# A change to a kernel

A Trainium2 kernel in raw Bass. Each change is traced through the code before it is run; then its result is given, and at the end why.

## The inputs

From the reference program:

~~~python
D_MODEL = 1024
BATCH = 1
SEQ = 1024
DEPTH = 1
GLA_HEADS = 4
GLA_DK = 64
GLA_DV = 128
GLA_RANK = 16
GLA_GATE_TEMP = 16.0
GLA_CHUNK = 64
GLA_WIDTH = GLA_HEADS * GLA_DV
DIFF_HEADS = 4
DIFF_DH = 64
DIFF_DV = 2 * DIFF_DH
DIFF_WIDTH = DIFF_HEADS * DIFF_DV
Q_BLOCK = 128
MIX_WIDTH = GLA_WIDTH + DIFF_WIDTH
REL_BUCKETS = 32
REL_MAX_DIST = 128
D_FF = 2816
CONV_WIDTH = 3
N_MOD = 6
EPS = 1e-6
IN_SIZES = (
    GLA_HEADS * GLA_DK,
    GLA_HEADS * GLA_DK,
    GLA_WIDTH,
    GLA_WIDTH,
    GLA_RANK,
    GLA_RANK,
    DIFF_HEADS * 2 * DIFF_DH,
    DIFF_HEADS * 2 * DIFF_DH,
    DIFF_WIDTH,
)
IN_TOTAL = sum(IN_SIZES)
_first_inputs = first_inputs
_narrow_inputs = first_inputs
DEPTH_2 = 2
GRID_W = 64
CTX_LEN = 256
MIX_WIDTH_2 = D_MODEL
S5_WIDTH = (3 * MIX_WIDTH_2) // 4
FNET_WIDTH = MIX_WIDTH_2 - S5_WIDTH
S5_H = 16
S5_GROUPS = S5_WIDTH // S5_H
S5_P = 64
FNET_GROUPS = 4
FNET_GW = FNET_WIDTH // FNET_GROUPS
POOL_WIDTH = MIX_WIDTH_2 // 2
CONV_K = 3
def setup_inputs(seed=0):
    out = dict(first_inputs(seed))
    for name, value in second_inputs(seed + 1).items():
        if name != "x":
            out[name + "_2"] = value
    return out
def setup_inputs(seed=0):
    import zlib
    import numpy as np
    out = dict(_drawn_inputs(seed))
    spreads = {}
    factors = {'diff_lambda_q1': 30.656,
     'diff_lambda_q2': 8.0,
     'ctx_2': 64.0,
     'c_ctx_2': 64.0,
     'norm_g_2': 8.0,
     'ada_b_2': 3.869,
     's5_lam_re_2': 64.0,
     's5_lam_im_2': 37.728,
     's5_log_step_2': 58.92,
     's5_b_re_2': 49.072,
     's5_b_im_2': 43.24,
     's5_c_re_2': 53.624,
     's5_c_im_2': 50.536,
     's5_d_2': 7.824,
     's5_glu_w_2': 2.905,
     's5_glu_b_2': 42.532,
     'pool_scale_2': 41.186,
     'final_g_2': 8.005}
    for name, (base, spread) in spreads.items():
        noise = np.random.default_rng([zlib.crc32(name.encode()), seed]).standard_normal(out[name].shape)
        drawn = base * np.exp(spread * noise) if base else spread * noise
        out[name] = __import__('jax').numpy.asarray(drawn.astype(out[name].dtype))
    for name, factor in factors.items():
        out[name] = (out[name] * factor).astype(out[name].dtype)
    return out
~~~

## The kernel

This version passes the check below. Parts that the changes do not touch are left out, as marked.

~~~python
import numpy as np
import concourse.bass as bass
from concourse import mybir
from contextlib import ExitStack
F32 = mybir.dt.float32
F32R = mybir.dt.float32r
ACT = mybir.ActivationFunctionType
ALU = mybir.AluOpType
P = 128
D = 1024
L = 1024
KD = D // P
# ... lines 13 to 63 left out
def in_pairs(engine, n, body, after_first=lambda: None):
# ... lines 65 to 83 left out
    def __init__(self, nc, ctx):
        self.staged = [ctx.enter_context(nc.sbuf_tensor(f"w_staged{s}", [P, D], F32)) for s in range(2)]
        self.hi = [ctx.enter_context(nc.sbuf_tensor(f"w_hi{s}", [P, D], F32R)) for s in range(2)]
        self.lo = [ctx.enter_context(nc.sbuf_tensor(f"w_lo{s}", [P, D], F32R)) for s in range(2)]
        self.loaded = [ctx.enter_context(nc.semaphore(f"w_loaded{s}")) for s in range(2)]
        self.hi_ready = ctx.enter_context(nc.semaphore("w_hi_ready"))
        self.split = ctx.enter_context(nc.semaphore("w_split"))
        self.done = ctx.enter_context(nc.semaphore("strip_done"))
        self.evacuated = ctx.enter_context(nc.semaphore("strip_evacuated"))
        self.loads = [0, 0]
        self.ready = 0
        self.late = False
        self.strips = 0
        self.taken = 0
def project(nc, st, name, weights, n, kb, rhs_hi, rhs_lo, tokens, evacuator, evacuate, store=None, before=(), beside=None, stats=None,
            after=None, ahead=(), tail=None, late=False):
    base, loads, taken, ready = st.strips, tuple(st.loads), st.taken, st.ready
# ... lines 101 to 270 left out
    st.ready = len(ahead)
    st.late = late
    st.loads = [loads[0] + 16 * ((n + 1) // 2), loads[1] + 16 * (n // 2)]
def odd_mixer(nc, g, st, rhs_hi, rhs_lo, odd, proj, before, ahead):
    S = 4
# ... lines 276 to 281 left out
    base, loads, taken = st.strips, tuple(st.loads), st.taken
    room = odd[:, 0:S, :].rearrange("p a t -> p (a t)")
# ... lines 284 to 290 left out
        loaded = ctx.enter_context(nc.semaphore("pool_loaded"))
# ... lines 292 to 432 left out
    st.ready = len(ahead)
    st.late = True
    st.taken += FIRST_Z
    st.loads = [loads[0] + 16 * (n // 2), loads[1] + 16 * (n // 2)]
class Store:
    def __init__(self, nc, ctx, name, tokens, to, back=None):
        self.places = [ctx.enter_context(nc.sbuf_tensor(f"{name}_place{s}", [P, tokens], F32)) for s in range(2)]
        self.stored = [ctx.enter_context(nc.semaphore(f"{name}_stored{s}")) for s in range(2)]
        self.to, self.back = to, back
class Norms:
    def __init__(self, nc, ctx):
# ... lines 444 to 448 left out
        self.inverted = ctx.enter_context(nc.semaphore("norm_inverted"))
# ... lines 450 to 452 left out
        self.hi_ready = ctx.enter_context(nc.semaphore("norm_hi_ready"))
        self.split = ctx.enter_context(nc.semaphore("norm_split"))
# ... lines 455 to 472 left out
    def sync(self, sp):
        pass
# ... lines 475 to 482 left out
class InverseRms(Part):
    def __init__(self, nc, g, nm, ctx, name, x, kb, tokens, rstd=None, psum=None, squares=None, acc=None, cols=None, halved=False):
# ... lines 485 to 487 left out
        if squares is None:
            self.sq = [ctx.enter_context(nc.sbuf_tensor(f"sq_{name}{s}", [P, tokens], F32))[:, :] for s in range(2)]
        self.acc = acc
        if acc is None:
            self.acc = ctx.enter_context(nc.sbuf_tensor(f"acc_{name}", [P, tokens], F32))[:, :]
        self.rstd, self.in_sbuf, self.placed0 = rstd, rstd is not None, nm.n_placed
        nm.n_placed += self.in_sbuf
        if cols is None:
            cols = ctx.enter_context(nc.sbuf_tensor(f"rms_cols_{name}", [P, whole_lines(tokens // P)], F32))[:, 0:tokens // P]
        self.cols = cols
        if psum is None:
            psum = ctx.enter_context(nc.psum_tensor(f"ps_{name}", [P, -(-tokens // BANK) * BANK], F32))
# ... lines 500 to 582 left out
    def __init__(self, nc, g, nm, ctx, name, x, kb, weight, scale, shift, hi, lo, rstd, t, halved=False):
        self.nc, self.g, self.nm, self.x, self.kb, self.t, self.rstd = nc, g, nm, x, kb, t, rstd
        self.gain = ctx.enter_context(nc.sbuf_tensor(f"gain_{name}", [P, whole_lines(kb)], F32))[:, 0:kb]
        self.weight, self.scale, self.shift, self.hi, self.lo = weight, scale, shift, hi, lo
        self.split0, self.gain0, self.scaled0 = nm.n_split, nm.n_gains, nm.n_scaled
        self.half0, self.halved = nm.n_half_split, halved
        nm.n_half_split += halved
        nm.n_split += kb
        nm.n_gains += 1
        nm.n_scaled += kb
# ... lines 593 to 629 left out
    def __init__(self, nc, g, nm, ctx, name, x, kb, tokens, psum, squares, cols=None):
        super().__init__(nc, g, nm, ctx, name, x, kb, tokens, None, psum, squares, squares[0], cols)
        nm.n_strips, nm.n_added = self.strips0, self.added0
        self.squared = ctx.enter_context(nc.semaphore(f"squared_{name}"))
        self.counted = ctx.enter_context(nc.semaphore(f"counted_{name}"))
# ... lines 635 to 645 left out
    def __init__(self, nc, g, nm, ctx, name, x, kb, weight, scale, shift, hi, lo, rms, t, summed=False, inverted=False, also=None):
        self.nm, self.rms, self.summed, self.inverted, self.also = nm, rms, summed, inverted, also
        self.split = ScaleSplit(nc, g, nm, ctx, name, x, kb, weight, scale, shift, hi, lo, rms.rstd, t, rms.halved)
        self.kb, self.split0, self.half0 = kb, self.split.split0, self.split.half0
# ... lines 650 to 672 left out
    def __init__(self, nc, nm, x, kb, hi, lo):
        self.nc, self.nm, self.x, self.kb, self.hi, self.lo = nc, nm, x, kb, hi, lo
        self.split0 = nm.n_split
        nm.n_split += kb
# ... lines 677 to 689 left out
    def __init__(self, x, dram, loaded, scalar_reads=False):
        self.x, self.dram, self.loaded, self.scalar_reads = x, dram, loaded, scalar_reads
    def sync(self, sp):
        sp.dma_start(self.x, self.dram.rearrange("(k p) t -> p k t", p=P)).then_inc(self.loaded, 16)
# ... lines 694 to 722 left out
NPAR = sum(a * b for _, (a, b) in PAR_SIZES)
# ... lines 724 to 738 left out
        self.nc, self.g, self.f, self.par = nc, g, f, par
# ... lines 740 to 745 left out
        self.loaded = ctx.enter_context(nc.semaphore("s5_par_in_loaded"))
        self.by_dve = ctx.enter_context(nc.semaphore("s5_by_dve"))
        self.by_act = ctx.enter_context(nc.semaphore("s5_by_act"))
        self.by_pool = ctx.enter_context(nc.semaphore("s5_par_by_pool"))
# ... lines 750 to 762 left out
    def sync(self, sp):
        for to, name in ((self.b_in, "s5_b"), (self.par[:, 2 * GROUPS * SH:4 * GROUPS * SH], "s5_c")):
            sp.dma_start(to, self.g.dram[name]).then_inc(self.loaded, 16)
# ... lines 766 to 869 left out
        v, out, by_pool = self.nc.gpsimd, self.out, self.by_pool
# ... lines 871 to 876 left out
        for rows, ahead in ((lower, True), (upper, False)):
# ... lines 878 to 886 left out
        v, out, by_pool = self.nc.gpsimd, self.out, self.by_pool
# ... lines 888 to 893 left out
        to, x, y, op = (("bb_re", b_re, b_im, ALU.subtract), ("bb_im", b_im, b_re, ALU.add))[half]
# ... lines 895 to 1011 left out
def projections(nc, g, st, x_in, qk, fwd, mixed, kst_tok, decay, norm, hi, lo, cond, image_stored):
# ... lines 1013 to 1020 left out
    FIRST = 4
# ... lines 1022 to 1024 left out
    base, loads = st.strips, tuple(st.loads)
# ... lines 1026 to 1033 left out
    with ExitStack() as ctx:
# ... lines 1035 to 1048 left out
        stored = g.early("v_stored")
# ... lines 1050 to 1290 left out
    st.ready = 0
    st.loads = [loads[0] + 16 * ((n + 1) // 2), loads[1] + 16 * (n // 2)]
def gla_mixer(nc, g, mixed, kd, vtok, qk, fwd, kst_tok, decay, states):
# ... lines 1294 to 1297 left out
    with ExitStack() as ctx:
# ... lines 1299 to 1312 left out
        done = g.early("gla_done")
# ... lines 1314 to 1369 left out
        def _(pe):
# ... lines 1371 to 1410 left out
            def turn(b):
                pe.wait_ge(scaled, b + 1)
                for j in range(2):
                    for h in range(2):
                        last = nc.tensor.transpose(ps_o[b % 2][:, h, j * P:(j + 1) * P], o_n[b % 2][:, h, j, :], ident)
                last.then_inc(turned, 1)
# ... lines 1417 to 1433 left out
        def _(dve):
            def chain(i, r):
# ... lines 1436 to 1440 left out
                before, chunk = order[r - 1], order[r]
# ... lines 1442 to 1497 left out
class BiasLine:
    def __init__(self, nc, g, ctx, onehot, line):
        self.nc, self.g, self.onehot, self.line = nc, g, onehot, line
        self.table = ctx.enter_context(nc.sbuf_tensor("rel_table", [BUCKETS, HEADS], F32))
        self.loaded = g.early("bias_loaded")
        self.looked_up = g.early("bias_looked_up")
        self.copied = g.early("bias_copied")
        self.stored = g.early("bias_line_stored")
    def load(self, act):
        act.dma_start(self.table[:, :], self.g.dram["rel_table"]).then_inc(self.loaded, 16)
        act.dma_start(self.onehot, self.g.dram["onehot"]).then_inc(self.loaded, 16)
# ... lines 1509 to 1517 left out
    def store(self, act):
        act.wait_ge(self.copied, LINE // BANK)
        act.dma_start(self.g.dram["line"], self.line).then_inc(self.stored, 16)
# ... lines 1521 to 1524 left out
def diff_lambda(nc, g, lam, ctx):
# ... lines 1526 to 1528 left out
    loaded = g.early("lambda_loaded")
    by_dve = g.early("lambda_by_dve")
    by_act = g.early("lambda_by_act")
    def load(act):
        act.dma_start(rows[:, :, :].rearrange("p a d -> p (a d)"), g.dram["lambda"].to_broadcast([P, 4 * DK])).then_inc(loaded, 16)
# ... lines 1534 to 1548 left out
class Positions(Part):
    def __init__(self, nc, g, ctx, room):
        self.nc, self.g = nc, g
        self.row, self.part, self.step = room[:, 0, :].bitcast(mybir.dt.int32), room[:, 1, :].bitcast(mybir.dt.int32), room[:, 2:4, :]
        self.loaded = g.early("pos_loaded")
        self.by_dve = g.early("pos_by_dve")
    def sync(self, sp):
        sp.dma_start(self.row, self.g.dram["positions"]).then_inc(self.loaded, 16)
    def vector(self, dve):
        v, part, by_dve = self.nc.vector, self.part, self.by_dve
        high, low = self.step[:, 0, 0:L - 1], self.step[:, 1, 0:L - 1]
# ... lines 1560 to 1575 left out
def general_bias(nc, g, image_stored):
# ... lines 1577 to 1579 left out
    with ExitStack() as ctx:
# ... lines 1581 to 1588 left out
        loaded = g.early("general_loaded")
        prepared = g.early("general_prepared")
        by_dve = g.early("general_by_dve")
        stored = g.early("general_stored")
# ... lines 1593 to 1645 left out
def diff_attention(nc, g, st, mixed, kd, vtok, lam, image_stored):
    N = HEADS * TT
    base, loads = st.strips, tuple(st.loads)
    with ExitStack() as ctx:
# ... lines 1650 to 1656 left out
        top, low, total, inv = (tile(f"att_{n}", [P, N, 2]) for n in ("top", "low", "total", "inv"))
# ... lines 1658 to 1710 left out
        def _(pe):
# ... lines 1712 to 1723 left out
            def turn(n):
                pe.wait_ge(joined, n + 1)
                if n:
                    pe.wait_ge(copied, n)
                for k in range(TT):
                    last = nc.tensor.transpose(ps_t[:, k, :], a[n % 2][:, k * P:(k + 1) * P], ident)
                last.then_inc(turned, 1)
# ... lines 1731 to 1834 left out
    st.ready = 2
class ChunksBack:
    def __init__(self, nc, g, ctx, u, norm, spilled, most, last):
        self.nc, self.g, self.u, self.norm, self.spilled, self.most, self.last = nc, g, u, norm, spilled, most, last
    def load(self, sp, i):
        if i == 0:
            sp.wait_ge(self.spilled, 16)
            sp.wait_ge(self.norm.nm.scaled, self.norm.split.scaled0 + KD)
        n = P // SH
        rows = self.g.dram["u"][i * P:(i + 1) * P, :, :]
        for j in range(CT):
            sp.dma_start(self.u[j * SH:(j + 1) * SH, i * n:(i + 1) * n, :], rows[:, j, :].rearrange("(g h) c -> h g c", h=SH)).then_inc(self.most if i < K5 - 1 else self.last, 16)
# ... lines 1847 to 1850 left out
class StepMatrices:
    N = GROUPS // MB
    OPS = 12
    def __init__(self, nc, g, ctx, room, par):
# ... lines 1855 to 1857 left out
        self.of = par_views(par)
# ... lines 1859 to 1863 left out
        self.by_pool = ctx.enter_context(nc.semaphore("s5_by_pool"))
        self.turned = ctx.enter_context(nc.semaphore("s5_turned"))
        self.tapped = ctx.enter_context(nc.semaphore("s5_tapped"))
# ... lines 1867 to 1888 left out
    def all_stored(self, sp):
        sp.wait_ge(self.cp_stored, 16 * self.N)
        sp.wait_ge(self.bt_stored, 16 * self.N)
        sp.wait_ge(self.taps_stored, 16 * CT * self.N)
# ... lines 1893 to 1923 left out
    def turn(self, pe, b, ps):
        pe.wait_ge(self.by_pool, self.OPS * (b + 1))
        for c in range(2):
            for i in range(MB):
                last = self.nc.tensor.transpose(self.turned_view(ps)[:, c, i, :], self.bp[:, c, i].rearrange("p j h -> p (j h)"),
                                                self.g.consts[:, CONST["ident"]:CONST["ident"] + P])
        last.then_inc(self.turned, 1)
# ... lines 1931 to 1958 left out
class SecondAda:
    FIRST = 12
# ... lines 1961 to 1964 left out
    def __init__(self, nc, g, ctx, cond, w):
        self.nc, self.g, self.cond = nc, g, cond
        self.w = w
        self.acc = [ctx.enter_context(nc.sbuf_tensor(f"ada2_acc{s}", [P, 2, BANK], F32)) for s in range(2)]
        self.loaded = [ctx.enter_context(nc.semaphore(f"ada2_loaded{s}")) for s in range(2)]
        self.weighted = ctx.enter_context(nc.semaphore("ada2_weighted"))
        self.summed = ctx.enter_context(nc.semaphore("ada2_summed"))
        self.modulated = ctx.enter_context(nc.semaphore("ada2_modulated"))
# ... lines 1973 to 1978 left out
    def load(self, sp, q):
        if q >= 2:
            sp.wait_ge(self.weighted, self.ops(q - 1))
        sp.dma_start(self.w[q % 2], self.g.dram["w_ada"][self.FIRST + q // 4, :, (q % 4) * self.WIDE:(q % 4 + 1) * self.WIDE]
                     ).then_inc(self.loaded[q % 2], 16)
# ... lines 1984 to 2010 left out
    def modulate(self, dve, p, ps):
        dve.wait_ge(self.summed, p + 1)
        at = 4 * (self.FIRST + p)
# ... lines 2014 to 2020 stand in the diff
    gate_f = g.mod[:, G_F:G_F + KD, 0]
    ONES = g.ones[:, 0:1].to_broadcast([P, D])
# ... lines 2023 to 2028 left out
    def quarters(j):
        return [q for q in range(3 * (j - 1), 3 * j) if 0 <= q < ada.QUARTERS]
    def pieces(j):
        ready = lambda j: ada.finished(min(3 * (j - 1) + 1, ada.QUARTERS) - 1) if j >= 1 else 0
        return range(ready(j - 1), ready(j))
    with ExitStack() as ctx:
        centred = ctx.enter_context(nc.semaphore("ff_centred"))
        silued = ctx.enter_context(nc.semaphore("ff_silued"))
        tapped = ctx.enter_context(nc.semaphore("ff_tapped"))
# ... lines 2038 to 2043 left out
        window = ps_up[0][:, :]
# ... lines 2045 to 2048 left out
        def _(sp):
            ada.load(sp, 0)
            ada.load(sp, 1)
# ... lines 2052 to 2057 stand in the diff
                    mats.store_cp(sp, (i - 7) // 3)
                if i >= 8 and i % 3 == 2 and (i - 8) // 3 < mats.N:
                    mats.store_rest(sp, (i - 8) // 3)
                if i >= 9 and i % 3 == 0 and (i - 9) // 3 < mats.N:
                    mats.store_lags(sp, (i - 9) // 3, range(3, 6))
                if i >= 10 and i % 3 == 1 and (i - 10) // 3 < mats.N:
                    mats.store_lags(sp, (i - 10) // 3, range(6, CT))
                if i == gate_unit(context.SUMS - 1):
# ... lines 2066 to 2071 stand in the diff
            for i in range(2, n + 2):
                pool.wait_ge(st.hi_ready, base + i + 1)
                nc.gpsimd.tensor_tensor(st.lo[i % 2][:, :], st.staged[i % 2][:, :], st.hi[i % 2][:, :].bitcast(F32),
                                        ALU.subtract).then_inc(st.split, 1)
                if i == 2:
                    mats.make_skip(pool)
                b = (i - 2) // 3
                if b < mats.N:
                    if i % 3 == 2:
                        mats.pool_first(pool, b)
                    elif i % 3 == 0:
# ... lines 2083 to 2087 left out
        def _(pe):
# ... lines 2089 to 2104 left out
            def down_rows(j):
                pe.wait_ge(st.split, base + down_unit(j) + 1)
                pe.wait_ge(a_low, j + 1)
                for k in range(KD):
                    if k >= len(ps_dn):
                        pe.wait_ge(added, KD * j + k - len(ps_dn) + 1)
# ... lines 2111 to 2146 left out
            for j in range(1, KF):
# ... lines 2148 to 2164 left out
                if j <= mats.N:
                    pe.wait_ge(tapped, 4 * j + 2)
                    mats.turn(pe, j - 1, window)
                up(val_unit(j), 1, range(4, 6))
                if j <= mats.N:
                    pe.wait_ge(mats.bt_out, j)
                elif len(pieces(j)):
                    pe.wait_ge(tapped, 4 * j + 2)
# ... lines 2173 to 2176 left out
                if j == context.SUMS:
                    pe.wait_ge(tapped, 4 * j + 2)
                    context.sums(pe, window)
                if j == context.APPLY:
                    pe.wait_ge(tapped, 4 * j + 2)
# ... lines 2182 to 2188 left out
        def _(act):
            def high(i):
                act.wait_ge(st.loaded[i % 2], loads[i % 2] + 16 * (i // 2) + 16)
                act.wait_ge(st.done, base + i - 1)
                nc.scalar.copy(st.hi[i % 2][:, :], st.staged[i % 2][:, :]).then_inc(st.hi_ready, 1)
            def centre(j, which, t):
# ... lines 2195 to 2201 left out
                nc.scalar.activation(t[:, :], ps_up[which][:, :], ACT.Identity, scale=tap(1, col),
                                     bias=g.vecs[:, at:at + 1]).then_inc(centred, 1)
            before.scalar(act)
            for j in range(KF):
                centre(j, 0, t_gate)
                if j:
                    high(3 * j + 1)
                if j + 1 < KF:
                    high(3 * j + 2)
                act.wait_ge(tapped, 4 * j + 2)
                nc.scalar.activation(t_gate[:, :], t_gate[:, :], ACT.Silu).then_inc(silued, 1)
# ... lines 2213 to 2218 stand in the diff
                    context.root(act)
                high(3 * j + 3 if j + 1 < KF else n - 1)
                act.wait_ge(merged, j + 1)
                if j >= 2:
                    act.wait_ge(st.done, base + down_unit(j - 2) + 1)
                nc.scalar.copy(a_hi[j % 2][:, :], t_val[:, :]).then_inc(a_high, 1)
            for k in range(KD):
                act.wait_ge(added, KD * (KF - 2) + k + 1)
                into.first.square(act, k)
# ... lines 2228 to 2233 stand in the diff
            def accumulate(j):
                for k in range(KD):
                    if k < KD - 1:
# ... lines 2237 to 2241 left out
                    nc.vector.scalar_tensor_tensor(x[:, k, :], ps_dn[k % len(ps_dn)][:, :], gate_f[:, k:k + 1], x[:, k, :],
                                                   ALU.mult, ALU.add).then_inc(added, 1)
            def taps(j, which, t):
                col = j + which * KF
                dve.wait_ge(centred, 2 * j + which + 1)
                nc.vector.scalar_tensor_tensor(t[:, 1:L], ps_up[which][:, 0:L - 1], tap(0, col), t[:, 1:L],
                                               ALU.mult, ALU.add).then_inc(tapped, 1)
                dve.wait_ge(tapped, 4 * j + 2 * which + 1)
                nc.vector.scalar_tensor_tensor(t[:, 0:L - 1], ps_up[which][:, 1:L], tap(2, col), t[:, 0:L - 1],
                                               ALU.mult, ALU.add).then_inc(tapped, 1)
            before.vector(dve)
            for j in range(KF):
                if 0 < j < KF - 1:
                    accumulate(j - 1)
                taps(j, 0, t_gate)
                for q in quarters(j)[1:]:
                    ada.weigh(dve, q)
                if 1 <= j <= mats.N:
                    mats.take_taps(dve, j - 1, window)
                for p in pieces(j):
                    ada.modulate(dve, p, window)
                if j == context.SUMS:
                    context.mean(dve, window)
                if j == context.APPLY:
                    context.apply(dve, window)
                taps(j, 1, t_val)
                if j == context.SUMS:
                    context.inverse(dve)
                dve.wait_ge(silued, j + 1)
                dve.wait_ge(tapped, 4 * j + 4)
# ... lines 2272 to 2277 stand in the diff
                    context.adds(dve)
            accumulate(KF - 2)
            into.vector(dve)
    st.strips += n
    st.ready = len(ahead)
    st.loads = [loads[0] + 16 * (n // 2), loads[1] + 16 * (n // 2)]
class IntoBlockTwo:
    BY_POOL = KD // 2
    def __init__(self, nc, g, ctx, x, first, second, sq, spilled):
        self.nc, self.g, self.x, self.first, self.second, self.sq, self.spilled = nc, g, x, first, second, sq, spilled
        self.scaled = ctx.enter_context(nc.semaphore("x2_scaled"))
        self.by_pool = ctx.enter_context(nc.semaphore("x2_coded_by_pool"))
        self.by_dve = ctx.enter_context(nc.semaphore("x2_coded_by_dve"))
        self.squared = ctx.enter_context(nc.semaphore("x2_squared"))
        self.pool_added = ctx.enter_context(nc.semaphore("x2_added_by_pool"))
        self.dve_added = ctx.enter_context(nc.semaphore("x2_added_by_dve"))
# ... lines 2294 to 2299 left out
    def coded(self, engine, k):
        if k < self.BY_POOL:
            engine.wait_ge(self.by_pool, k + 1)
        else:
            engine.wait_ge(self.by_dve, k - self.BY_POOL + 1)
# ... lines 2305 to 2351 left out
class ContextNorm:
    SUMS, APPLY = KF - 3, KF - 2
    def __init__(self, nc, g, ctx, xc, room, weight, scale, shift):
        self.nc, self.g, self.xc, self.weight, self.scale, self.shift = nc, g, xc, weight, scale, shift
        self.sq = [r.rearrange("p c n -> p (c n)").rearrange("p (k t) -> p k t", t=LC) for r in room]
        self.cols = ctx.enter_context(nc.sbuf_tensor("context_cols", [P, LC // P], F32))
        self.gain = ctx.enter_context(nc.sbuf_tensor("context_gain", [P, KD], F32))
        self.loaded = ctx.enter_context(nc.semaphore("context_loaded"))
        self.squared = ctx.enter_context(nc.semaphore("context_squared"))
        self.added = ctx.enter_context(nc.semaphore("context_added"))
        self.summed = ctx.enter_context(nc.semaphore("context_summed"))
        self.inverted = ctx.enter_context(nc.semaphore("context_inverted"))
        self.rooted = ctx.enter_context(nc.semaphore("context_rooted"))
        self.spread = ctx.enter_context(nc.semaphore("context_spread"))
        self.scaled = ctx.enter_context(nc.semaphore("context_scaled"))
    def load(self, sp):
        sp.dma_start(self.xc, self.g.dram["ctx"].rearrange("(k p) t -> p k t", p=P)).then_inc(self.loaded, 16)
# ... lines 2369 to 2409 left out
class SplitContext(Part):
    def __init__(self, nc, ctx, xc, hi, lo):
        self.nc, self.xc, self.hi, self.lo = nc, xc, hi, lo
        self.high = ctx.enter_context(nc.semaphore("context_high"))
        self.low = ctx.enter_context(nc.semaphore("context_low"))
# ... lines 2415 to 2426 left out
def scan_and_outputs(nc, g, f, st, u, hist, hi, lo, over_hi, over_lo, back, bt_loaded):
    N, UP = GROUPS // GB, GROUPS // MB
    S = 2
    n = S + KD
    base, loads, taken = st.strips, tuple(st.loads), st.taken
    rhs_hi, rhs_lo = hi[:, :, LC:LS], lo[:, :, LC:LS]
    u_f, free_hi, free_lo = over_hi[:, :, 0:LC], over_hi[:, :, LC:LS], over_lo[:, :, LC:LS]
    low = over_lo[:, :, 0:LC]
    first_room, room = bt_rooms(lo[:, :, 0:LC].bitcast(F32), hi[:, :, 0:LC].bitcast(F32)), bt_rooms(over_lo, over_hi)
# ... lines 2436 to 2465 left out
    def update_matrix(b, c, i):
        at = (c * MB + i) * P
        return (room if b >= slots else first_room)[b % slots][:, at // LC, at % LC:at % LC + P]
# ... lines 2469 to 2471 left out
    with ExitStack() as ctx:
        t1 = ctx.enter_context(nc.sbuf_tensor("s5_t1", [P, 2, GROUPS], F32))
        t2 = ctx.enter_context(nc.sbuf_tensor("s5_t2", [P, 2, GROUPS], F32))
        ps_a = ctx.enter_context(nc.psum_tensor("ps_updates", [P, 2, 2, BANK], F32))
        ps_b = ctx.enter_context(nc.psum_tensor("ps_strips", [P, 2, L], F32))
# ... lines 2477 to 2482 stand in the diff
        stepped = ctx.enter_context(nc.semaphore("s5_stepped"))
        z_stored = [ctx.enter_context(nc.semaphore(f"z_stored{s}")) for s in range(2)]
        cleared = ctx.enter_context(nc.semaphore("fnet_cleared"))
# ... lines 2486 to 2491 left out
        loaded = [ctx.enter_context(nc.semaphore(f"s5_out_loaded{s}")) for s in range(ROOMS)]
        gathered = [ctx.enter_context(nc.semaphore(f"s5_gathered_{d}")) for d in ("fwd", "bwd")]
        done = ctx.enter_context(nc.semaphore("s5_out_done"))
        gelued = ctx.enter_context(nc.semaphore("s5_gelued"))
        stored = [ctx.enter_context(nc.semaphore(f"s5_out_stored{s}")) for s in range(2)]
# ... lines 2497 to 2503 left out
        def _(sp):
            def weights(i, s):
                sp.dma_start(st.staged[s][:, :], g.dram["w_fz"][i]).then_inc(st.loaded[s], 16)
            back.load(sp, K5 - 1)
            for b in range(slots, UP):
                sp.wait_ge(updated, b - (slots - 1))
                load_bt(nc, g, sp, b, room[b % slots], bt_loaded[b % slots])
            def put(j, s):
                sp.wait_ge(st.evacuated, taken + j + (S + 1))
                sp.dma_start(g.dram["z"][j].rearrange("p (r t) -> p r t", t=LC), z[s]).then_inc(z_stored[s], 16)
# ... lines 2514 to 2519 stand in the diff
                sp.wait_ge(st.split, base + n - 1 + i)
                sp.dma_start(st.staged[i][:, 0:width], g.dram["w_glu"][i]).then_inc(st.loaded[i], 16)
            put(KD - 2, 0)
# ... lines 2523 to 2532 left out
            def load(b):
                s = b % ROOMS
                sp.dma_start(cp_room[s], g.dram["cp"][b].rearrange("p c i n -> p (c i n)").rearrange("p (r t) -> p r t", t=cp_room[s].shape[-1])
                             ).then_inc(loaded[s], 16)
                sp.dma_start(tap_room[s], g.dram["toeplitz"][b].rearrange("p i n -> p (i n)").rearrange("p (r t) -> p r t", t=tap_room[s].shape[-1])
                             ).then_inc(loaded[s], 16)
# ... lines 2539 to 2543 left out
            load(2)
            for b in range(ROOMS, N):
# ... lines 2546 to 2550 left out
                load(b)
            for s in range(2):
                sp.wait_ge(stored[s], 16 * (N // 2))
# ... lines 2554 to 2559 stand in the diff
            pool.wait_ge(gathered[1], 2)
            for i in range(2):
                pool.wait_ge(st.hi_ready, base + n + i + 1)
                nc.gpsimd.tensor_tensor(st.lo[i][:, 0:width], st.staged[i][:, 0:width], st.hi[i][:, 0:width].bitcast(F32),
                                        ALU.subtract).then_inc(st.split, 1)
# ... lines 2565 to 2658 left out
        def _(act):
            def high(i, s, turn, width=D):
# ... lines 2661 to 2672 left out
            def gate(j, s, turn, first):
                act.wait_ge(st.done, j + (base + S + 1))
                if not first:
                    act.wait_ge(z_stored[s], turn * 16)
# ... lines 2677 to 2680 left out
            nc.scalar.copy(u_m[:, :, 1:LC + 1], u_f[:, PER - 1::PER, :][:, :, ::-1]).then_inc(by_act, 1)
            nc.scalar.copy(u_m[:, :, LC + 1:HALF], u_f[:, PER - 2::PER, 1:LC][:, :, ::-1]).then_inc(by_act, 1)
            act.wait_ge(by_pe, 1)
            nc.scalar.copy(mixed, ps_w).then_inc(by_act, 1)
            nc.scalar.mul(minus, ps_w[:, 1, :, :], -1.0).then_inc(by_act, 1)
            for t in range(HT):
                act.wait_ge(by_pe, 2 + t)
                nc.scalar.copy(tok(t), ps_t[t % 2]).then_inc(by_act, 1)
            act.wait_ge(by_pe, FNET_IN)
            nc.scalar.copy(at_half, ps_t[0][0:1, 0, :, :]).then_inc(by_act, 1)
            act.wait_ge(by_pe, FNET_OUT)
            nc.scalar.copy(odd_part, ps_y[:, :, HALF:L - 1]).then_inc(by_act, 1)
            def gelu(b, s, turn, first):
                act.wait_ge(done, b + 1)
                if not first:
                    act.wait_ge(stored[s], turn * 16)
                nc.scalar.activation(y[s].rearrange("p i c -> p (i c)"), ps_b[:, s, 0:GB * NLAT], ACT.Gelu_apprx_tanh).then_inc(gelued, 1)
            def put(b, s):
                act.wait_ge(gelued, b + 1)
                act.dma_start(g.dram["y"][:, bass.ds(b * GB, GB), :], y[s]).then_inc(stored[s], 16)
            def batch(b, s, turn, first):
                if not first:
                    act.wait_ge(done, b - 1)
                nc.scalar.copy(states[s][lower, 0, :, :], of(lower, NCTX, b, 0)).then_inc(gathered[0], 1)
# ... lines 2705 to 2712 left out
        def _(dve):
            nc.vector.memset(hist[:, 0, :, :], 0.0).then_inc(stepped, 1)
            def backward(b, k, turn, first):
# ... lines 2716 to 2720 left out
                last.then_inc(high_placed, 1)
            in_pairs(dve, UP, backward)
            dve.wait_ge(low_placed, UP)
# ... lines 2724 to 2733 stand in the diff
                dve.wait_ge(stepped, at)
                nc.vector.tensor_tensor(t1[:, :, :], state, a1, ALU.mult).then_inc(stepped, 1)
                nc.vector.tensor_tensor(t2[:, ::-1, :], state, a2, ALU.mult).then_inc(stepped, 1)
                dve.wait_ge(stepped, at + 1)
# ... lines 2738 to 2748 stand in the diff
                    dve.wait_ge(done, b - 1)
                nc.vector.tensor_copy(states[s][lower, 1, :, :], of(lower, NCTX, b, 1))
                for c in range(2):
                    last = nc.vector.tensor_copy(states[s][upper, c, :, ::-1], of(upper, NCTX, b, c))
                last.then_inc(gathered[1], 1)
            def fold(i):
                even, odd = ps_y[:, i, 1:HALF], odd_part[:, i, :]
                nc.vector.tensor_tensor(yf[i][:, 1:HALF], even, odd, ALU.add).then_inc(folded, 1)
                nc.vector.tensor_tensor(yf[i][:, HALF + 1:L][:, ::-1], even, odd, ALU.subtract).then_inc(folded, 1)
# ... lines 2758 to 2766 left out
    st.ready = 2
    st.taken += n
    st.loads = [loads[0] + 16 * (n // 2), loads[1] + 16 * (n // 2)]
class LoadGelu(Part):
    def __init__(self, nc, g, nm, ctx, ya, hi, lo):
        self.nc, self.g, self.nm, self.ya, self.hi, self.lo = nc, g, nm, ya, hi, lo
        self.loaded = [ctx.enter_context(nc.semaphore(f"ya_loaded{k}")) for k in range(K5)]
        self.split0 = nm.n_split
        nm.n_split += K5
# ... lines 2776 to 2779 left out
    def sync(self, sp):
        chunks = self.g.dram["y"].rearrange("p g c -> (p g c)").rearrange("(t k p c) -> k p t c", t=CT, p=P, c=NLAT)
        for k in range(K5):
            sp.dma_start(self.ya[:, k, :].rearrange("p (t c) -> p t c", t=CT), chunks[k]).then_inc(self.loaded[k], 16)
    def scalar(self, act):
        for k in range(K5):
            act.wait_ge(self.loaded[k], 16)
            self.nc.scalar.copy(self.plain(self.hi, k), self.in_order(k)).then_inc(self.nm.hi_ready, 1)
    def vector(self, dve):
        for k in range(K5):
            dve.wait_ge(self.nm.hi_ready, self.split0 + k + 1)
            self.nc.vector.tensor_tensor(self.plain(self.lo, k), self.in_order(k), self.plain(self.hi, k).bitcast(F32),
                                         ALU.subtract).then_inc(self.nm.split, 1)
def store_output(nc, g, x, rms):
    with ExitStack() as ctx:
        scaled = ctx.enter_context(nc.semaphore("out_scaled"))
        stored = ctx.enter_context(nc.semaphore("out_stored"))
# ... lines 2797 to 2812 left out
        def _(sp):
            for k in range(KD):
                sp.wait_ge(scaled, k + 1)
                sp.dma_start(g.dram["out"][k * P:(k + 1) * P, :], x[:, k, :]).then_inc(stored, 16)
            sp.wait_ge(stored, 16 * KD)
class Tiles:
    pass
def build(nc, dram, stop=None):
    g, f = Tiles(), Tiles()
    g.dram = dram
    whole = ExitStack()
    with whole:
        def tile(ctx, name, shape, dt=F32, side="left"):
            return ctx.enter_context(nc.sbuf_tensor(name, shape, dt, side=side))
        def semaphore(name):
            return whole.enter_context(nc.semaphore(name))
# ... lines 2829 to 2837 left out
        x_loaded = [semaphore(f"x_loaded{i}") for i in range(2)]
        x_spilled, z_loaded, yf_loaded = semaphore("x_spilled"), semaphore("z_loaded"), semaphore("yf_loaded")
# ... lines 2840 to 2845 left out
        g.early = early
# ... lines 2847 to 2855 left out
        def into(out, at=0):
            def evacuate(i, s, ps):
                return nc.vector.tensor_copy(out[:, bass.ds(i + at, 1), :].rearrange("p a t -> p (a t)"), ps)
# ... lines 2859 to 2864 stand in the diff
        mixed = tile(mixing, "mixed", [P, KD, L], side="right")
        x_in = tile(values, "x_in", [P, KD, L], side="right")
        vtok = x_in[:, :, :].rearrange("p t (h n) -> p t h n", n=P)
        tile(whole, "to_line", [P, TO_LINE])
        st = Streams(nc, whole)
        st.g = g
# ... lines 2871 to 2877 left out
        with ExitStack() as ctx:
            hi, lo = tile(ctx, "h_hi", [P, KD, L], F32R), tile(ctx, "h_lo", [P, KD, L], F32R)
            norm = ScaleSplit(nc, g, nm, ctx, "n1", x_in, KD, vec("attn_norm"), mod(SC_A, 0), mod(SH_A, 0), hi, lo,
# ... lines 2881 to 2901 left out
        ps_next = entering.enter_context(nc.psum_tensor("ps_next", [P, L], F32))
        cols_4 = tile(whole, "rms_cols_n4", [P, whole_lines(TT)])[:, 0:TT]
        par = tile(stepping, "s5_par", [P, whole_lines(NPAR)])[:, 0:NPAR]
        ps_n2 = stepping.enter_context(nc.psum_tensor("ps_n2", [P, L], F32))
        rms = InverseRms(nc, g, nm, stepping, "n2", x, KD, L, None, ps_n2, [mixed[:, s, :] for s in range(2)], mixed[:, 2, :], halved=True)
        with ExitStack() as ctx:
            hi, lo = tile(ctx, "mix_hi", [P, KD, L], F32R), tile(ctx, "mix_lo", [P, KD, L], F32R)
            project(nc, st, "mix", g.dram["w_out"], KD, KD, hi, lo, L, "vector", residual(x, G_A, 0),
                    before=(SplitParts(nc, nm, mixed, KD, hi, lo), LoadStrips(x[:, :, :], g.dram["x"], x_loaded[0])),
# ... lines 2911 to 2915 left out
        with ExitStack() as ctx:
            hi, lo = tile(ctx, "f_hi", [P, KD, L], F32R), tile(ctx, "f_lo", [P, KD, L], F32R)
            a_hi, a_lo = ([tile(ctx, f"ff_{n}{s}", [P, L], F32R) for s in range(2)] for n in ("hi", "lo"))
            t_gate, t_val, shared = (tile(ctx, f"ff_{n}", [P, L]) for n in ("gate", "val", "shared"))
            norm = NormaliseSplit(nc, g, nm, ctx, "n2", x, KD, vec("ffn_norm"), mod(SC_F, 0), mod(SH_F, 0), hi, lo, rms,
                                  [t_gate[:, :], t_val[:, :]], summed=True)
            ps_dn = [ps_n2, ctx.enter_context(nc.psum_tensor("ps_dn1", [P, L], F32))]
            ps_up = [ctx.enter_context(nc.psum_tensor("ps_up0", [P, L], F32)), ps_next]
            ps_dn.append(ps_next)
            after = RunningRms(nc, g, nm, ctx, "n3", x, KD, L, ps_up[0], [t_gate[:, :], t_val[:, :]])
            rms_4 = RunningRms(nc, g, nm, whole, "n4", x, KD, L, ps_next, [t_gate[:, :], t_val[:, :]], cols_4)
            flat = xc[:, :, :].rearrange("p k t -> p (k t)")
            ada = SecondAda(nc, g, ctx, cond, [flat[:, s * 2 * BANK:(s + 1) * 2 * BANK] for s in range(2)])
            context = ContextNorm(nc, g, ctx, xc[:, :, :], [a[:, :, :] for a in ada.acc], vec("norm_g"), mod(SC_0, 2), mod(SH_0, 2))
            squares_4 = [t[:, :] for t in (t_gate, t_val, shared)] + [a[:, :, :].rearrange("p c n -> p (c n)") for a in ada.acc] + [
# ... lines 2931 to 2937 stand in the diff
        u = x[:, :, :].rearrange("p k t -> p (k t)")[:, 0:GROUPS * NC5].rearrange("p (g c) -> p g c", c=NC5)
        scanning = whole.enter_context(ExitStack())
        with ExitStack() as ctx:
            parts = ctx.enter_context(ExitStack())
            hi, lo = tile(parts, "e_hi", [P, KD, LS], F32R), tile(parts, "e_lo", [P, KD, LS], F32R)
            with ExitStack() as inner:
# ... lines 2944 to 2946 left out
                context = SplitContext(nc, inner, xc[:, :, :], hi[:, :, 0:LC], lo[:, :, 0:LC])
# ... lines 2948 to 2956 left out
                project(nc, st, "u", g.dram["w_u"], K5, KD, hi, lo, LS, "vector", chunked, to_u,
                        before=(context, latents), ahead=[g.dram["w_fz"][i] for i in range(2)], tail=first_matrices)
# ... lines 2959 to 2967 left out
        with ExitStack() as ctx:
# ... lines 2969 to 2987 left out
            project(nc, st, "glu", g.dram["w_glu"], K5, K5, hi, lo, L, "scalar", gate, before=(gelu,) + loads + (GateInputs(),), after=mix,
                    ahead=[g.dram["w_eo"][i] for i in range(2)], late=True)
# ... lines 2990 to 2994 left out
        with ExitStack() as ctx:
            hi, lo = tile(ctx, "y_hi", [P, KD, L], F32R), tile(ctx, "y_lo", [P, KD, L], F32R)
            project(nc, st, "eo", g.dram["w_eo"], KD, KD, hi, lo, L, "vector", residual(x, G_0, 1),
                    before=(SplitParts(nc, nm, y, KD, hi, lo), LoadStrips(x[:, :, :], g.dram["x2"], x_loaded[1])), stats=rms,
                    ahead=[g.dram["w_opc"][i] for i in range(2)])
# ... lines 3000 to 3002 left out
        with ExitStack() as ctx:
            proj = tile(ctx, "odd_proj", [P, KD, L])
            hi, lo = tile(ctx, "o_hi", [P, KD, L], F32R), tile(ctx, "o_lo", [P, KD, L], F32R)
            norm = NormaliseSplit(nc, g, nm, ctx, "n5", x, KD, vec("norm_g", KD, KD), mod(SC_1, 1), mod(SH_1, 1), hi, lo, rms,
# ... lines 3007 to 3011 left out
        with ExitStack() as ctx:
            hi, lo = tile(ctx, "oy_hi", [P, KD, L], F32R), tile(ctx, "oy_lo", [P, KD, L], F32R)
            project(nc, st, "oo", g.dram["w_oo"], KD, KD, hi, lo, L, "vector", residual(x, G_1, 1),
                    before=(SplitParts(nc, nm, odd, KD, hi, lo),), stats=rms)
# ... lines 3016 to 3027 left out
def _constants():
# ... lines 3029 to 3044 left out
    turn = 2 * np.pi * ((t[:, None] * t[None, :]) % L) / L
# ... lines 3046 to 3106 left out
    dram = {n: nc.dram_tensor(f"in_{n}", v.shape, mybir.dt.int32 if v.dtype == np.int32 else F32, kind="ExternalInput").ap() for n, v in arrays.items()}
# ... lines 3108 to 3118 left out
~~~

## The check

Each version is built for the chip and then run in the instruction-level simulator with its race detector on. The run must end, and the outputs must be finite and agree with the reference within bounds. A version can fail by a data race, a semaphore race, a deadlock, NaN or inf, wrong values, a read of memory that it has not written, or a refusal by the build. The simulator fills memory that was never written with NaN and refuses most reads of bytes that still belong to an earlier tile.

## Change 1, to the kernel above

~~~diff
--- before.py
+++ after.py
@@ -2014,7 +2014,37 @@
         for c in range(self.conds(p)):
             self.nc.vector.tensor_tensor(self.g.mod[:, at:at + 4, 1 + c], self.columns(ps, p, c),
                                          self.g.vecs[:, VEC["b_ada"] + at:VEC["b_ada"] + at + 4], ALU.add).then_inc(self.modulated, 1)
-def gated_ffn(nc, g, st, x, hi, lo, ps_dn, before, t_gate, t_val, a_hi, a_lo, mats, ada, ahead, ps_up, context, into):
+class SplitAhead:
+    FIRST = 10
+    def __init__(self, nc, g, ctx, room):
+        self.nc, self.g = nc, g
+        self.whole, self.hi, self.lo = room[0], room[1].bitcast(F32R), room[2].bitcast(F32R)
+        self.loaded = ctx.enter_context(nc.semaphore("fz_ahead_loaded"))
+        self.high = ctx.enter_context(nc.semaphore("fz_ahead_high"))
+        self.low = ctx.enter_context(nc.semaphore("fz_ahead_low"))
+        self.stored = ctx.enter_context(nc.semaphore("fz_ahead_stored"))
+    def turn(self, j):
+        return [q for q in (j - self.FIRST,) if 0 <= q < KD]
+    def load(self, sp, q):
+        if q:
+            sp.wait_ge(self.low, q)
+        sp.dma_start(self.whole, self.g.dram["w_fz"][q + 2]).then_inc(self.loaded, 16)
+    def round(self, act, q):
+        act.wait_ge(self.loaded, 16 * q + 16)
+        if q:
+            act.wait_ge(self.low, q)
+        self.nc.scalar.copy(self.hi, self.whole).then_inc(self.high, 1)
+    def rest(self, dve, q):
+        dve.wait_ge(self.high, q + 1)
+        if q:
+            dve.wait_ge(self.stored, 16 * q)
+        self.nc.vector.tensor_tensor(self.lo, self.whole, self.hi.bitcast(F32), ALU.subtract).then_inc(self.low, 1)
+    def store(self, sp, q):
+        sp.wait_ge(self.low, q + 1)
+        sp.dma_start(self.g.dram["fz_lo"][q], self.lo.bitcast(F32)).then_inc(self.stored, 16)
+    def all_stored(self, engine):
+        engine.wait_ge(self.stored, 16 * KD)
+def gated_ffn(nc, g, st, x, hi, lo, ps_dn, before, t_gate, t_val, a_hi, a_lo, mats, ada, ahead, ps_up, context, into, early):
     base, loads = st.strips, tuple(st.loads)
     n = 3 * KF
     units = [g.dram["w_ff"][i] for i in list(range(n - 3)) + [n - 2, n - 3, n - 1]] + list(ahead)
@@ -2052,6 +2082,11 @@
             for i in range(2, n + 2):
                 sp.wait_ge(st.split, base + i - 1)
                 sp.dma_start(st.staged[i % 2][:, :], units[i]).then_inc(st.loaded[i % 2], 16)
+                for q in early.turn(i // 3):
+                    if i % 3 == 0:
+                        early.load(sp, q)
+                    elif i % 3 == 2:
+                        early.store(sp, q)
                 if 6 <= i < ada.QUARTERS + 4:
                     ada.load(sp, i - 4)
                 if i >= 7 and i % 3 == 1 and (i - 7) // 3 < mats.N:
@@ -2066,6 +2101,7 @@
                     sp.wait_ge(ada.weighted, ada.ops(ada.QUARTERS))
                     context.load(sp)
             mats.all_stored(sp)
+            early.all_stored(sp)
             into.spill(sp)
         @block.gpsimd
         def _(pool):
@@ -2213,6 +2249,8 @@
                 if 1 <= j <= mats.N:
                     mats.take_turned(act, j - 1, window)
                 centre(j, 1, t_val)
+                for q in early.turn(j):
+                    early.round(act, q)
                 if j == context.SUMS - 1:
                     context.squares(act)
                 if j == context.SUMS:
@@ -2228,6 +2266,7 @@
             into.first.root(act)
             high(n)
             high(n + 1)
+            early.all_stored(act)
             into.squares(act)
         @block.vector
         def _(dve):
@@ -2272,6 +2311,8 @@
                 nc.vector.tensor_tensor(t_val[:, :], t_val[:, :], t_gate[:, :], ALU.mult).then_inc(merged, 1)
                 dve.wait_ge(a_high, j + 1)
                 nc.vector.tensor_tensor(a_lo[j % 2][:, :], t_val[:, :], a_hi[j % 2][:, :].bitcast(F32), ALU.subtract).then_inc(a_low, 1)
+                for q in early.turn(j):
+                    early.rest(dve, q)
                 for q in quarters(j + 1)[0:1]:
                     ada.weigh(dve, q)
                 if j == context.SUMS - 1:
@@ -2477,6 +2518,8 @@
         ps_y = ps_a[:, :, :, :].rearrange("p i c n -> p i (c n)")
         ps_w = ps_b[:, 0, 0:BANK].rearrange("p (c i n) -> p c i n", c=2, n=P)
         ps_t = [ps_b[:, 1, s * BANK:(s + 1) * BANK].rearrange("p (c i n) -> p c i n", c=2, n=P) for s in range(2)]
+        mark = ctx.enter_context(nc.sbuf_tensor("s5_mark", [P, 1], F32))
+        low_loaded = [ctx.enter_context(nc.semaphore(f"fz_low_loaded{s}")) for s in range(2)]
         updated = ctx.enter_context(nc.semaphore("s5_updated"))
         low_placed = ctx.enter_context(nc.semaphore("s5_low_placed"))
         high_placed = ctx.enter_context(nc.semaphore("s5_high_placed"))
@@ -2514,6 +2557,8 @@
             for j in range(KD):
                 sp.wait_ge(st.split, base + j + 1)
                 weights(j + S, j % 2)
+                sp.wait_ge(st.done, base + j + 1)
+                sp.dma_start(st.lo[j % 2][:, :].bitcast(F32), g.dram["fz_lo"][j]).then_inc(low_loaded[j % 2], 16)
                 if j >= 2:
                     put(j - 2, j % 2)
             for i in range(2):
@@ -2554,6 +2599,10 @@
             sp.wait_ge(y_stored, 16 * S)
         @block.gpsimd
         def _(pool):
+            for i in range(S, n):
+                pool.wait_ge(st.hi_ready, base + i + 1)
+                pool.wait_ge(low_loaded[i % 2], 16 * ((i - S) // 2) + 16)
+                nc.gpsimd.memset(mark[:, :], 0.0).then_inc(st.split, 1)
             pool.wait_ge(st.done, base + n)
             nc.gpsimd.memset(u_m[:, :, 0:1], 0.0)
             nc.gpsimd.memset(fw, 0.0).then_inc(cleared, 1)
@@ -2724,10 +2773,6 @@
             dve.wait_ge(high_placed, UP)
             a1 = f.a1[:, :].rearrange("p (c g) -> p c g", c=2)
             a2 = f.a2[:, :].rearrange("p (c g) -> p c g", c=2)
-            def low_part(i):
-                dve.wait_ge(st.hi_ready, base + i + 1)
-                nc.vector.tensor_tensor(st.lo[i % 2][:, :], st.staged[i % 2][:, :], st.hi[i % 2][:, :].bitcast(F32),
-                                        ALU.subtract).then_inc(st.split, 1)
             def step(m):
                 at = 4 * m + 1
                 state, after = hist[:, m, :, :], hist[:, m + 1, :, :]
@@ -2738,11 +2783,8 @@
                 nc.vector.tensor_tensor(after, after, t1[:, :, :], ALU.add).then_inc(stepped, 1)
                 dve.wait_ge(stepped, at + 3)
                 nc.vector.tensor_tensor(after, after, t2[:, :, :], ALU.add).then_inc(stepped, 1)
-            split_behind = {13 + (48 * (i - S)) // 5: i for i in range(S, n)}
             for m in range(STEPS):
                 step(m)
-                if m in split_behind:
-                    low_part(split_behind[m])
             def gather(b):
                 s = b % 2
                 if b >= 2:
@@ -2859,6 +2901,7 @@
             return evacuate
         image_stored = semaphore("bias_image_stored")
         g.dram["toeplitz"] = nc.dram_tensor("scratch_toeplitz", (GROUPS // GB, P, GB, P), F32).ap()
+        g.dram["fz_lo"] = nc.dram_tensor("scratch_fz_lo", (KD, P, D), F32).ap()
         g.dram["spill"] = nc.dram_tensor("scratch_spill", (3 * HEADS, P, L), F32).ap()
         cond = tile(whole, "cond", [P, KD, 32])
         mixing, values, linear = (whole.enter_context(ExitStack()) for _ in range(3))
@@ -2931,7 +2974,8 @@
                 par[:, i * L:(i + 1) * L] for i in range(3)]
             gated_ffn(nc, g, st, x, hi, lo, ps_dn, norm, t_gate, t_val, a_hi, a_lo, StepMatrices(nc, g, ctx, shared, par), ada,
                       [g.dram["w_u"][i] for i in range(2)], ps_up, context,
-                      IntoBlockTwo(nc, g, ctx, x[:, :, :], after, rms_4, squares_4, x_spilled))
+                      IntoBlockTwo(nc, g, ctx, x[:, :, :], after, rms_4, squares_4, x_spilled),
+                      SplitAhead(nc, g, ctx, [par[:, i * L:(i + 1) * L] for i in range(3)]))
         stepping.close()
         if stop == "ffn":
             return
~~~

### Trace

1. The hunks, in order.
- New class `SplitAhead`: three [P, 1024] rooms, semaphores `fz_ahead_loaded/high/low/stored`, turns j = 10..17 for q = 0..7.
- SP loop of `gated_ffn`: `early.load` where i % 3 == 0, `early.store` where i % 3 == 2, with j = i // 3.
- SP tail: `early.all_stored(sp)` before `into.spill`.
- ScalarE: `early.round` after `centre(j, 1, t_val)`, then `all_stored` before `into.squares`.
- VectorE: `early.rest` after the `a_lo` subtract.
- Scan: new `mark` and `low_loaded`. SP loads `st.lo[j % 2]` from `fz_lo`, and Pool raises `st.split` with memsets.
- Scan: VectorE's `low_part` and `split_behind` are removed.
- Build: DRAM scratch `fz_lo` (8, 128, 1024). The call passes `par[:, 0:3072]` as three rooms.

2. Values. `load(q)` fetches `w_fz[q + 2]`, and the scan's strip j stages `weights(j + S, ...)` with S = 2, then loads `fz_lo[j]`. Both name the same strip. `hi` is an F32R copy and `lo` is whole minus hi, the same formula as the removed `low_part`. The indices agree.

3. Are `SplitAhead`'s own buffers ordered? `load(q)` waits `low >= q`, so the earlier readers of `whole` are done. `round(q)` waits loaded 16q+16 and `low >= q`. `rest(q)` waits high q+1 and stored 16q. Only one DMA is in flight per semaphore. The handshake is closed by those waits.

4. Scan, strip j = 0. SP waits split base+1 and loads staged[0]. It then waits done base+1, so PE has finished with `lo[0]`, and loads it with `low_loaded[0]` reaching 16. Pool at i = 2 waits hi_ready base+3 and low_loaded[0] >= 16, then raises split to base+3. For j = 2, Pool's i = 4 waits 32. For j = 7, i = 9 waits low_loaded[1] >= 16*3+16 = 64, the fourth load there. Two loads of one parity cannot overlap: the second waits for done of the strip that needs the first.

5. The removed `low_part` carried the wait on hi_ready. Pool now has it. The scan steps keep their own `stepped` waits. `mark` is written by Pool only and never read, but its eight memsets write the same bytes, and no wait here orders one after the one before it. GpSimd writing SBUF is legal.

6. SP's place in `gated_ffn`, turn j = 10, q = 0. The SP sequence, in part, is:
- i = 30: wait split base+29, issue units[30], `early.load(sp, 0)`, which has no wait at q = 0.
- i = 31: units[31].
- i = 32: units[32], then `early.store(sp, 0)`, which does `sp.wait_ge(self.low, 1)`.
- i = 33: units[33], only after that wait.
What raises `low` to 1, and does it need units[33]?

7. VectorE turn 10: `taps(10, 0)`, `taps(10, 1)`, the product into `t_val` raising `merged` to 11, then `dve.wait_ge(a_high, j + 1)`, which is a_high >= 11. The `a_lo` subtract follows and only then `early.rest(dve, 0)`, the first increment of `low`. So low >= 1 needs a_high >= 11.

8. ScalarE turn 10: `centre(10, 0)`, `high(31)`, `high(32)`, Silu, `centre(10, 1)`, `early.round(act, 0)`, then `high(3 * j + 3 ...)`, which is `high(33)`. After that come `act.wait_ge(merged, 11)` and the copy that raises `a_high` to 11. Since j + 1 = 11 < 22, the argument really is 33. ScalarE is in order, so a_high = 11 needs `high(33)`.

9. `high(33)` waits `st.loaded[1] >= loads[1] + 16 * 16 + 16`, an offset of 272. Slot 1 receives units 1, 3, ..., 33, which is seventeen loads, and 17 * 16 = 272. Through unit 31 the count is 256. Does another DMA raise that semaphore? In this function only `units[i]` with odd i does, and units[33] is issued at SP's i = 33. The cycle is complete: SP store(0) waits low; low waits VectorE's a_high 11; a_high waits ScalarE's high(33); high(33) waits SP's i = 33.

10. Can earlier counts rescue it? a_high gains one per turn, so turn 9 leaves it at 10. `low` is new and is raised nowhere but `rest`. The old loop had no SP wait on turn j's end before units[3j+3]; its `store_*` calls at i % 3 == 2 are for batch (i-8)//3, two turns behind. The hold is therefore on every schedule.

11. Is `par` free at turn 10? `StepMatrices` takes `self.of = par_views(par)`, and `s5_c` is loaded to columns 2*48*16 = 1536 to 3072. `turn` writes 2*MB blocks of 128 fp32 columns into `window`, which has 1024, so MB <= 4 and N >= 12. Pool runs batch b at i = 3b+2 and the following i, so batches 9 to 11 run at i = 29 to 37. SP's load at i = 30 waits only for split base+29 and writes columns 0 to 1023.

12. Do those batches read columns 0 to 1023? Columns 0 to 1535 have exactly the size of `bb_re` and `bb_im` (768 each), and groups 36 to 47 of the first would be columns 576 to 767. A read there would be unordered with the DMA, which is a race. The order of `PAR_SIZES` and the body of `pool_first` are left out, so this stays likely rather than shown. `round` writes columns 1024 to 2047; `rest`, the only writer of 2048 to 3071 in `SplitAhead`, is never reached.

13. Remaining places. `early.all_stored` on SP and ScalarE would precede the reuse of `par` by `squares_4`, which is the right guard, but it is behind the stall. The added SBUF is one small `mark` column.

14. Weighing. The cycle at turn 10 follows entirely from printed lines and holds on every schedule. The `par` overlap may be reported a few units sooner, but it depends on an unseen layout. The forecast is a run that stops with SP at `low >= 1`, ScalarE at `high(33)` and VectorE at `a_high >= 11`. The race is the main alternative.

Verdict before the run: it deadlocks (chance of passing: 2 in 100).

### Result

The version failed with a data race.

~~~text
RaceCondition: Single-core race (core 0)
READ(s5_par) without proper synchronization with prior op WRITE(s5_par) that updates fz_ahead_loaded to 16, but this READ only waited on fz_ahead_loaded >= 0 since its last clear or decrement (4 increments before that are not counted). The prior op is SDMA packets on HWDGE queue of SP (qSPDynamicHW) engines 0,1,2,3,4,5,6,7,8,9,10,11,12,13,14,15 (#280 on engine 0).
Prior Instruction I-6671 :  SP DMACopy out=[dt.float32@s5_par_set:[[4800, 128], [1, 1024]]] in=[dt.float32@in_w_fz_set+262144:[[1024, 128], [1, 1024]]] queue=qSPDynamicHW mode=Copy oob_is_err=True cce_op=AluOpType.bypass single_packet=False ant_dge_precooked=True  update:S[fz_ahead_loaded]+=16
Current Instruction I-7203 :  PL TensorTensor wait:S[s5_by_pool]>=108 out=[dt.float32@s5_bp_set:[[768, 128], [1, 384]]] in=[dt.float32@s5_par_set+432:[[4800, 128], [16, 3], [0, 8], [1, 16]], dt.float32@s5_par_set+3288:[[4800, 128], [1, 24], [0, 16]]] op=AluOpType.mult  update:S[s5_by_pool]++1
~~~

## Why change 1 failed

Another version passed the same check. Against the failing version (the hunks that bear on the fault; 6 others are left out):

~~~diff
--- before.py
+++ after.py
@@ -2015,35 +2015,41 @@
             self.nc.vector.tensor_tensor(self.g.mod[:, at:at + 4, 1 + c], self.columns(ps, p, c),
                                          self.g.vecs[:, VEC["b_ada"] + at:VEC["b_ada"] + at + 4], ALU.add).then_inc(self.modulated, 1)
 class SplitAhead:
-    FIRST = 10
-    def __init__(self, nc, g, ctx, room):
-        self.nc, self.g = nc, g
-        self.whole, self.hi, self.lo = room[0], room[1].bitcast(F32R), room[2].bitcast(F32R)
-        self.loaded = ctx.enter_context(nc.semaphore("fz_ahead_loaded"))
+    SLOT = 50
+    BEHIND_GATE = {18: 2, 20: 5, 21: 7}
+    BEHIND_VALUE = {16: 0, 17: 1, 18: 3, 19: 4, 20: 6}
+    def __init__(self, nc, g, ctx, room, mats):
+        self.nc, self.g, self.mats = nc, g, mats
+        self.room, self.hi = room[0:2], [r.bitcast(F32R) for r in room[2:4]]
+        self.loaded = [ctx.enter_context(nc.semaphore(f"fz_ahead_loaded{s}")) for s in range(2)]
         self.high = ctx.enter_context(nc.semaphore("fz_ahead_high"))
         self.low = ctx.enter_context(nc.semaphore("fz_ahead_low"))
-        self.stored = ctx.enter_context(nc.semaphore("fz_ahead_stored"))
-    def turn(self, j):
-        return [q for q in (j - self.FIRST,) if 0 <= q < KD]
-    def load(self, sp, q):
-        if q:
-            sp.wait_ge(self.low, q)
-        sp.dma_start(self.whole, self.g.dram["w_fz"][q + 2]).then_inc(self.loaded, 16)
+        self.stored = [ctx.enter_context(nc.semaphore(f"fz_ahead_stored{s}")) for s in range(2)]
+    def sync(self, sp, i):
+        q = (i - self.SLOT) // 2
+        if (i - self.SLOT) % 2 == 0 and 0 <= q < KD:
+            if q == 0:
+                sp.wait_ge(self.mats.by_pool, self.mats.N * self.mats.OPS)
+                sp.wait_ge(self.mats.tapped, self.mats.N)
+            if q >= 2:
+                sp.wait_ge(self.stored[q % 2], 16 * (q // 2))
+            sp.dma_start(self.room[q % 2], self.g.dram["w_fz"][q + 2]).then_inc(self.loaded[q % 2], 16)
+        q = (i - self.SLOT - 3) // 2
+        if (i - self.SLOT - 3) % 2 == 0 and 0 <= q < KD:
+            sp.wait_ge(self.low, q + 1)
+            sp.dma_start(self.g.dram["fz_lo"][q], self.room[q % 2]).then_inc(self.stored[q % 2], 16)
     def round(self, act, q):
-        act.wait_ge(self.loaded, 16 * q + 16)
-        if q:
-            act.wait_ge(self.low, q)
-        self.nc.scalar.copy(self.hi, self.whole).then_inc(self.high, 1)
+        act.wait_ge(self.loaded[q % 2], 16 * (q // 2) + 16)
+        if q >= 2:
+            act.wait_ge(self.low, q - 1)
+        self.nc.scalar.copy(self.hi[q % 2], self.room[q % 2]).then_inc(self.high, 1)
     def rest(self, dve, q):
         dve.wait_ge(self.high, q + 1)
-        if q:
-            dve.wait_ge(self.stored, 16 * q)
-        self.nc.vector.tensor_tensor(self.lo, self.whole, self.hi.bitcast(F32), ALU.subtract).then_inc(self.low, 1)
-    def store(self, sp, q):
-        sp.wait_ge(self.low, q + 1)
-        sp.dma_start(self.g.dram["fz_lo"][q], self.lo.bitcast(F32)).then_inc(self.stored, 16)
+        room = self.room[q % 2]
+        self.nc.vector.tensor_tensor(room.bitcast(F32R), room, self.hi[q % 2].bitcast(F32), ALU.subtract).then_inc(self.low, 1)
     def all_stored(self, engine):
-        engine.wait_ge(self.stored, 16 * KD)
+        for s in range(2):
+            engine.wait_ge(self.stored[s], 16 * (KD // 2))
 def gated_ffn(nc, g, st, x, hi, lo, ps_dn, before, t_gate, t_val, a_hi, a_lo, mats, ada, ahead, ps_up, context, into, early):
     base, loads = st.strips, tuple(st.loads)
     n = 3 * KF
@@ -2082,11 +2088,6 @@
             for i in range(2, n + 2):
                 sp.wait_ge(st.split, base + i - 1)
                 sp.dma_start(st.staged[i % 2][:, :], units[i]).then_inc(st.loaded[i % 2], 16)
-                for q in early.turn(i // 3):
-                    if i % 3 == 0:
-                        early.load(sp, q)
-                    elif i % 3 == 2:
-                        early.store(sp, q)
                 if 6 <= i < ada.QUARTERS + 4:
                     ada.load(sp, i - 4)
                 if i >= 7 and i % 3 == 1 and (i - 7) // 3 < mats.N:
@@ -2100,6 +2101,7 @@
                 if i == gate_unit(context.SUMS - 1):
                     sp.wait_ge(ada.weighted, ada.ops(ada.QUARTERS))
                     context.load(sp)
+                early.sync(sp, i)
             mats.all_stored(sp)
             early.all_stored(sp)
             into.spill(sp)
@@ -2972,10 +2978,11 @@
             context = ContextNorm(nc, g, ctx, xc[:, :, :], [a[:, :, :] for a in ada.acc], vec("norm_g"), mod(SC_0, 2), mod(SH_0, 2))
             squares_4 = [t[:, :] for t in (t_gate, t_val, shared)] + [a[:, :, :].rearrange("p c n -> p (c n)") for a in ada.acc] + [
                 par[:, i * L:(i + 1) * L] for i in range(3)]
-            gated_ffn(nc, g, st, x, hi, lo, ps_dn, norm, t_gate, t_val, a_hi, a_lo, StepMatrices(nc, g, ctx, shared, par), ada,
+            mats = StepMatrices(nc, g, ctx, shared, par)
+            gated_ffn(nc, g, st, x, hi, lo, ps_dn, norm, t_gate, t_val, a_hi, a_lo, mats, ada,
                       [g.dram["w_u"][i] for i in range(2)], ps_up, context,
                       IntoBlockTwo(nc, g, ctx, x[:, :, :], after, rms_4, squares_4, x_spilled),
-                      SplitAhead(nc, g, ctx, [par[:, i * L:(i + 1) * L] for i in range(3)]))
+                      SplitAhead(nc, g, ctx, [par[:, i * L:(i + 1) * L] for i in range(4)], mats))
         stepping.close()
         if stop == "ffn":
             return
~~~

`SplitAhead` takes its rooms from `par[:, i * L:(i + 1) * L]`, and the same `par` goes to `StepMatrices`. At SP's i = 30, `early.load(sp, 0)` copies `w_fz[2]` (source offset 262144 = 2 * 131072) into `par` columns 0 to 1023. Its only cover is `sp.wait_ge(st.split, base + i - 1)`, which is base+29 and means that Pool has split unit 28.

Pool starts batch 9 after unit 29. The instruction named waits `s5_by_pool` >= 108 = 9 * 12, so it belongs to batch 9. It reads `par` from column 432 (27 blocks of 16), inside the columns being overwritten. Nothing orders the two, and Pool waits on no `fz_ahead_loaded`. Its output of 384 columns is three blocks of 128.

The repair starts at `SLOT = 50` and, for q = 0, waits `by_pool` for N * OPS and `tapped` for N before the first load. That is a cure: Pool's work on every batch is finished first. In the kernel before the change, the printed late reuse of `par` is `squares_4`, passed to `IntoBlockTwo`, whose `squares` is called only after the loop.

The rule comes from the message and the code. The Trainium skill's page "Trainium Architecture — The Big Picture" says that the engines run in parallel and synchronize only through semaphores, and that unsynchronized access to the same memory is a real hazard. So on a chip Pool could multiply by weights instead of the parameters: harm.

The trace in hindsight. Step 14 went wrong: "The forecast is a run that stops with SP at `low >= 1`". Steps 11 and 12 had already found the real pair and left it as "likely rather than shown". Two printed facts made it strong: `StepMatrices` holds `par_views(par)`, and the first room takes most of the columns ahead of `s5_c`. The trace's own numbers also gave the order: the DMA goes out at i = 30 and batch 9 starts behind unit 29, both ahead of the stall at i = 32. Ranking by certainty hid which came first.

Step 12's example, groups 36 to 47, assumed four per batch. The message shows three, starting at block 27.

The cycle in steps 6 to 10 follows from the printed lines, but it was not run to the end. The passing version does not have it. Its tables name turn 16 for q = 0 and turn 21 for q = 7; the lines that use the tables are not printed. Even the last `high` of those turns is `high(51)` and `high(65)`, and the stores come only at i = 53 and i = 67, when SP has already issued those units.

To carry over. When a change lends a live buffer to a new DMA in mid-loop, list the buffer's remaining readers on every engine and find the wait that covers the last of them. When a stall is found as well, compare the loop slots of the two before ranking them.
